# A change to a kernel

A Trainium2 kernel in Tile for eight cores. Each change is traced through the code before it is run; then its result is given, and at the end why.

## The inputs

From the reference program:

~~~python
D_MODEL = 2048
BATCH = 1
SEQ = 512
DEPTH = 1
N_META = 16
CHUNK = 128
PAD = CHUNK - N_META
A_HEADS = 8
A_DK = 64
A_DV = 2 * A_DK
Q_W = A_HEADS * 2 * A_DK
V_W = A_HEADS * A_DV
D_SSM = D_MODEL
S_HEADDIM = 64
S_HEADS = D_SSM // S_HEADDIM
S_GROUPS = 4
S_HPG = S_HEADS // S_GROUPS
S_STATE = 128
S_CONV = 4
CONV_DIM = D_SSM + 2 * S_GROUPS * S_STATE
SPLIT_SIZES = [Q_W, Q_W, V_W, V_W, D_SSM, CONV_DIM, S_HEADS, D_MODEL, D_MODEL]
P_IN = sum(SPLIT_SIZES)
SPLIT_IDX = [int(v) for v in np.cumsum(SPLIT_SIZES)[:-1]]
EPS = 1e-6
NEG = -1e30
kernel_name = 'hybrid_diffattn_ssd_gated_merge'
_first_inputs = setup_float32
_narrow_inputs = setup_float32
~~~

The reference program's inputs, by name, type and shape, before any split over the cores:

~~~text
x: bfloat16 [1, 512, 2048]
meta: bfloat16 [16, 2048]
norm_g: bfloat16 [1, 2048]
w_in: bfloat16 [1, 2048, 13344]
conv_w: bfloat16 [1, 4, 3072]
conv_b: bfloat16 [1, 3072]
dt_bias: bfloat16 [1, 32]
a_log: bfloat16 [1, 32]
d_skip: bfloat16 [1, 32]
ssm_norm_g: bfloat16 [1, 2048]
lam_q1: bfloat16 [1, 64]
lam_k1: bfloat16 [1, 64]
lam_q2: bfloat16 [1, 64]
lam_k2: bfloat16 [1, 64]
subln_g: bfloat16 [1, 128]
w_br_attn: bfloat16 [1, 1024, 2048]
w_br_ssm: bfloat16 [1, 2048, 2048]
w_out: bfloat16 [1, 2048, 2048]
final_g: bfloat16 [2048]
~~~

## The kernel

This version passes the check below.

~~~python
import math
import ml_dtypes
import numpy as np
import concourse.bass as bass
import concourse.tile as tile
from concourse import mybir
F32 = mybir.dt.float32
BF = mybir.dt.bfloat16
ACT = mybir.ActivationFunctionType
ALU = mybir.AluOpType
AX = mybir.AxisListType
D = 2048
KT = 16
NT = 4
M = 16
S = 512
L = S + M
EPS = 1e-6
GROUP = [list(range(8))]
CORES = ("core_a", "core_b", "hbm")
O_Q, O_K, O_V, O_G, O_Z = 0, 1024, 2048, 3072, 4096
O_XS, O_B, O_C, O_DT = 6144, 8192, 8704, 9216
O_MA, O_MS = 9248, 11296
def input_shard_spec():
    return {
        "w_br_attn": (None, None, CORES),
        "w_br_ssm": (None, None, CORES),
        "w_out": (None, None, CORES),
        "final_g": (CORES,),
        "ssm_norm_g": (None, CORES),
        "dt_bias": (None, CORES),
        "a_log": (None, CORES),
        "d_skip": (None, CORES),
    }
def _tables():
    i = np.arange(128)
    ident = np.eye(128, dtype=np.float32)
    tri_le = (i[:, None] <= i[None, :]).astype(np.float32)
    tri_gt = (i[:, None] > i[None, :]).astype(np.float32)
    neg = np.where(i[None, :] > i[:, None], np.float32(-1e30), np.float32(0))
    ones = np.ones((128, 128), np.float32)
    mm = np.zeros((128, 128), np.float32)
    mm[:M] = 1.0
    consts = np.concatenate([ident, tri_le, tri_gt, neg, ones, mm], axis=1).astype(ml_dtypes.bfloat16)
    j = np.arange(L)
    alibi = np.zeros((8, 2, L), np.float32)
    for h in range(8):
        s = 2.0 ** (-(h + 1))
        alibi[h, 0] = s * 128 * (j // 128)
        alibi[h, 1] = s * (j % 128)
    return consts, alibi.reshape(8, 2 * L).astype(ml_dtypes.bfloat16)
def kernel(tc, ins, outs):
    nc = tc.nc
    V, A, G, T, SY = nc.vector, nc.scalar, nc.gpsimd, nc.tensor, nc.sync
    consts_np, alibi_np = _tables()
    consts_d = nc.inline_tensor(consts_np, name="consts_tab")
    alibi_d = nc.inline_tensor(alibi_np, name="alibi_tab")
    pid = nc.partition_id()
    grp = pid // 2
    par = pid % 2
    x, w_in = ins["x"], ins["w_in"]
    out = outs[0]
    from contextlib import ExitStack
    with ExitStack() as es:
        cp = es.enter_context(tc.tile_pool(name="cp", bufs=1))
        wp = es.enter_context(tc.tile_pool(name="wp", bufs=2))
        pp = es.enter_context(tc.tile_pool(name="pp", bufs=2, space=bass.MemoryType.PSUM))
        pt = es.enter_context(tc.tile_pool(name="pt", bufs=2, space=bass.MemoryType.PSUM))
        ps = es.enter_context(tc.tile_pool(name="ps", bufs=2, space=bass.MemoryType.PSUM))
        pm = es.enter_context(tc.tile_pool(name="pm", bufs=1, space=bass.MemoryType.PSUM))
        py_ = es.enter_context(tc.tile_pool(name="py", bufs=1, space=bass.MemoryType.PSUM))
        kT = [cp.tile([128, L], BF, name=f"kT{m}") for m in range(2)]
        for m in range(2):
            G.memset(kT[m][64 * (1 - m):64 * (1 - m) + 64, :], 0.0)
        xall = cp.tile([128, NT, D], BF, name="xall")
        xt = [xall[:, t, :] for t in range(NT)]
        xflat = xall[:].rearrange("p t d -> p (t d)")
        xm_ = cp.tile([128, D], BF, name="xm", tag="w_ba")
        xm = xm_[0:M, :]
        identt = cp.tile([128, 128], BF, name="identt")
        ident = identt[:]
        con = cp.tile([128, 640], BF, name="con")
        tri_le, tri_gt = con[:, 0:128], con[:, 128:256]
        neg, ones, mmask = con[:, 256:384], con[:, 384:512], con[:, 512:513]
        rows = cp.tile([19, 128], BF, name="rows")
        rcv = cp.tile([5, 384], BF, name="rcv")
        cw, cb_ = ins["conv_w"], ins["conv_b"]
        xo = pid * 256
        bco = grp * 128 + par * 512
        def xload(t):
            SY.dma_start(out=xt[t], in_=x[0, t * 128:(t + 1) * 128, :])
        def wsrc(off, n, k0=0, k1=KT):
            return w_in[0, k0 * 128:k1 * 128, bass.ds(off, n)].rearrange("(k p) c -> p k c", p=128)
        def wload(t_, off, n, k0=0, k1=KT):
            SY.dma_start(out=t_[:, k0:k1, :], in_=wsrc(off, n, k0, k1))
        w_xs = cp.tile([128, KT, 256], BF, name="w_xs", tag="w_xs")
        w_bc = cp.tile([128, KT, 128], BF, name="w_bc")
        w_vd = cp.tile([128, KT, 132], BF, name="w_vd")
        w_kqz = cp.tile([128, 8448], BF, name="w_kqz")
        w_k = w_kqz[:, 0:2048].rearrange("p (k c) -> p k c", c=128)
        w_q = w_kqz[:, 2048:4096].rearrange("p (k c) -> p k c", c=128)
        w_z = w_kqz[:, 4096:8192].rearrange("p (k c) -> p k c", c=256)
        w_g = cp.tile([128, KT, 128], BF, name="w_g")
        w_m = cp.tile([128, KT, 512], BF, name="w_m", tag="w_m")
        dtb = cp.tile([128, 4], BF, name="dtb")
        alog = cp.tile([128, 4], BF, name="alog")
        dsk = cp.tile([128, 2], BF, name="dsk")
        lamv = cp.tile([128, 4, 64], BF, name="lamv")
        fg = cp.tile([128, 256], BF, name="fg")
        SY.dma_start(out=ident, in_=consts_d[:, 0:128])
        A.dma_start(out=rows[0:16, :], in_=ins["norm_g"][0, :].rearrange("(k c) -> k c", c=128))
        for h_ in range(2):
            SY.dma_start(out=xall[:, 0, h_ * 1024:(h_ + 1) * 1024], in_=x[0, 0:128, h_ * 1024:(h_ + 1) * 1024])
        xload(1)
        wload(w_xs, xo + O_XS, 256, 0, 8)
        wload(w_xs, xo + O_XS, 256, 8, 16)
        xload(2)
        A.dma_start(out=xm, in_=ins["meta"][:, :])
        xload(3)
        SY.dma_start(out=rcv[0:4, 0:256], in_=cw[0, :, bass.ds(xo, 256)])
        SY.dma_start(out=rcv[4:5, 0:256], in_=cb_[0:1, bass.ds(xo, 256)])
        SY.dma_start(out=rcv[0:4, 256:384], in_=cw[0, :, bass.ds(bco + 2048, 128)])
        SY.dma_start(out=rcv[4:5, 256:384], in_=cb_[0:1, bass.ds(bco + 2048, 128)])
        wload(w_bc, bco + O_B, 128)
        for m in range(2):
            o = 64 * (1 - m)
            SY.dma_start(out=kT[m][o:o + 2, :], in_=alibi_d[bass.ds(pid, 1), :].rearrange("o (a l) -> (o a) l", a=2))
        wload(w_k, pid * 128 + O_K, 128)
        wload(w_q, pid * 128 + O_Q, 128)
        A.dma_start(out=con[:], in_=consts_d[:, 128:768])
        SY.dma_start(out=w_vd[:, :, 0:128], in_=wsrc(pid * 128 + O_V, 128))
        SY.dma_start(out=w_vd[:, :, 128:132], in_=wsrc(pid * 4 + O_DT, 4))
        wload(w_g, pid * 128 + O_G, 128)
        SY.dma_start(out=dtb[:], in_=ins["dt_bias"][0:1, :].to_broadcast([128, 4]))
        SY.dma_start(out=alog[:], in_=ins["a_log"][0:1, :].to_broadcast([128, 4]))
        SY.dma_start(out=rows[16:18, :], in_=ins["ssm_norm_g"][0, :].rearrange("(k c) -> k c", c=128))
        SY.dma_start(out=rows[18:19, :], in_=ins["subln_g"][0:1, :])
        for i, n in enumerate(["lam_q1", "lam_q2", "lam_k1", "lam_k2"]):
            SY.dma_start(out=lamv[:, i, :], in_=ins[n][0:1, :].to_broadcast([128, 64]))
        for t in range(2):
            for hh in range(2):
                SY.dma_start(out=dsk[64 * hh:64 * hh + 64, t:t + 1], in_=ins["d_skip"][0:1, 2 * t + hh:2 * t + hh + 1].to_broadcast([64, 1]))
        gated = []
        def gdma(out, in_):
            gated.append(SY.dma_start(out=out, in_=in_))
        gdma(w_z, wsrc(pid * 256 + O_Z, 256))
        for i in range(0, KT, 8):
            gdma(out=w_m[:, i:i + 8, 0:256], in_=wsrc(pid * 256 + O_MA, 256, i, i + 8))
            gdma(out=w_m[:, i:i + 8, 256:512], in_=wsrc(pid * 256 + O_MS, 256, i, i + 8))
        w_o = cp.tile([128, 16, 256], BF, name="w_o")
        gdma(out=w_o[:], in_=ins["w_out"][0].rearrange("(k p) c -> p k c", p=128))
        gdma(out=fg[:], in_=ins["final_g"][:].unsqueeze(0).to_broadcast([128, 256]))
        xres = cp.tile([128, NT, 256], BF, name="xres")
        gdma(out=xres[:], in_=x[0, :, bass.ds(xo, 256)].rearrange("(t p) c -> p t c", p=128))
        w_ba = cp.tile([128, 8, 256], BF, name="w_ba", tag="w_ba")
        gdma(out=w_ba[:], in_=ins["w_br_attn"][0].rearrange("(k p) c -> p k c", p=128))
        w_bs = cp.tile([128, 16, 256], BF, name="w_bs", tag="w_xs")
        gdma(out=w_bs[:], in_=ins["w_br_ssm"][0].rearrange("(k p) c -> p k c", p=128))
        ssq = cp.tile([128, 5, 2], F32, name="ssq")
        G.memset(ssq[:], 0.0)
        epst = cp.tile([128, 1], F32, name="epst")
        G.memset(epst[:], EPS)
        nhalf = cp.tile([128, 16], F32, name="nhalf")
        G.memset(nhalf[:], -0.5)
        qT = [cp.tile([128, S], BF, name=f"qT{m}") for m in range(2)]
        raw = [cp.tile([128, 3 + L], BF, name=f"raw{i}") for i in range(3)]
        xdt = [cp.tile([128, 4, 128], BF, name=f"xdt{c}") for c in range(NT)]
        prb = [cp.tile([128, 4, 128], BF, name=f"prb{c}") for c in range(NT)]
        yg_all = [cp.tile([128, 8, 258], BF, name=f"yga{t}") for t in range(NT)]
        yg_mine = cp.tile([128, NT, 258], BF, name="yg_mine")
        oa_all = [cp.tile([128, 8, 128], BF, name=f"oaa{t}") for t in range(NT)]
        oa_mine = cp.tile([128, NT, 128], BF, name="oa_mine")
        bc_all = cp.tile([128, 8, L], BF, name="bc_all")
        bct = cp.tile([128, 2, L], BF, name="bct")
        mg_all = [xflat[:, 2048 * t:2048 * t + 2048].rearrange("p (r c f) -> p r c f", r=8, c=2) for t in range(NT)]
        mg_mine = cp.tile([128, NT, 2, 128], BF, name="mg_mine")
        f_all = [yg_all[t][:, :, 0:257] for t in range(NT)]
        f_mine = cp.tile([128, NT, 257], BF, name="f_mine")
        with tc.manual_schedule(engines={mybir.EngineType.PE, mybir.EngineType.Pool}):
            uT = cp.tile([128, KT, L], BF, name="uT", tag="uT")
            cols = cp.tile([128, 40], F32, name="cols")
            gcol = cols[:, 0:16]
            rstd = cp.tile([128, 5], F32, name="rstd")
            ms = cp.tile([128, 5], F32, name="ms")
            def sumsq(t, xa, P_):
                ja = cp.tile([128, D // 2], BF, name="ja", tag="junk")
                A.activation(ja[0:P_], xa[:, 0:1024], ACT.Square, scale=D ** -0.5, accum_out=ssq[0:P_, t, 0:1])
                jv = cp.tile([128, D // 2], BF, name="jv", tag="junkv")
                V.scalar_tensor_tensor(jv[0:P_], xa[:, 1024:], 1.0 / D, xa[:, 1024:], ALU.mult, ALU.mult, accum_out=ssq[0:P_, t, 1:2])
            def xtrans(t):
                o = M + t * 128
                for ka, kb, pool, tag in ((0, 5, pt, "pt"), (5, 11, ps, "ps"), (11, 16, pt, "pt")):
                    n = kb - ka
                    tp = pool.tile([128, n, 128], BF, name="tp", tag=tag)
                    for k in range(ka, kb):
                        T.transpose(tp[:, k - ka, :], xt[t][:, k * 128:(k + 1) * 128], ident)
                    if tag == "pt":
                        V.tensor_tensor(uT[:, ka:kb, o:o + 128], tp[:], gcol[:, ka:kb].unsqueeze(2).to_broadcast([128, n, 128]), ALU.mult)
                    else:
                        for k in range(ka, kb):
                            A.activation(uT[:, k, o:o + 128], tp[:, k - ka, :], ACT.Copy, scale=gcol[:, k:k + 1])
            pr = pm.tile([128, 64], BF, name="pr", tag="pm")
            T.transpose(pr[:, 0:16], rows[0:16, :], ident[0:16, 0:16])
            V.tensor_copy(cols[:, 0:16], pr[:, 0:16])
            for t in range(2):
                xtrans(t)
                sumsq(t, xt[t], 128)
            def mmrange(p, w, c0, a, b):
                for k in range(KT):
                    T.matmul(p[:, a:b], lhsT=w[:, k, c0:c0 + 128], rhs=uT[:, k, M + a:M + b], start=k == 0, stop=k == KT - 1)
            def mmmeta(p2, w, c0):
                for k in range(KT):
                    T.matmul(p2[:, 0:M], lhsT=w[:, k, c0:c0 + 128], rhs=uT[:, k, 0:M], start=k == 0, stop=k == KT - 1)
            pxs = [pp.tile([128, S], F32, name="p", tag="pp") for _ in range(2)]
            for i in range(2):
                mmrange(pxs[i], w_xs, i * 128, 0, 256)
                xtrans(2 + i)
                sumsq(2 + i, xt[2 + i], 128)
            tpm = pt.tile([128, 16, M], BF, name="tpm", tag="pt")
            for k in range(KT):
                T.transpose(tpm[:, k, :], xm[:, k * 128:(k + 1) * 128], ident[0:M, 0:M])
            V.tensor_tensor(uT[:, :, 0:M], tpm[:], gcol.unsqueeze(2).to_broadcast([128, 16, M]), ALU.mult)
            sumsq(4, xm, M)
            V.tensor_tensor(ms[:], ssq[:, :, 0], ssq[:, :, 1], ALU.add)
            A.activation(ms[:], ms[:], ACT.Sqrt, bias=epst[:])
            V.reciprocal(rstd[:], ms[:])
            dg = cp.tile([128, 5, 128], F32, name="dg", tag="junk")
            for t in range(5):
                V.tensor_scalar(dg[:, t, :], ident, rstd[:, t:t + 1], None, ALU.mult)
            onesf = cp.tile([128, 128], F32, name="onesf", tag="junkv")
            G.memset(onesf[:], 1.0)
            rsh = cp.tile([128, 5], F32, name="rsh")
            V.tensor_scalar_mul(rsh[:], rstd[:], 0.5)
            prc = pm.tile([128, 64], BF, name="prc", tag="pm")
            for i in range(3):
                T.transpose(prc[:, 6 * i:6 * i + 5], rcv[:, i * 128:(i + 1) * 128], ident[0:5, 0:5])
            hcv = cp.tile([128, 18], F32, name="hcv")
            V.tensor_scalar_mul(hcv[:].rearrange("p (i j) -> p i j", j=6)[:, :, 0:5], prc[:, 0:18].rearrange("p (i j) -> p i j", j=6)[:, :, 0:5], 0.5)
            def cwc(i, j):
                return hcv[:, 6 * i + j:6 * i + j + 1]
            for i in range(3):
                G.memset(raw[i][:, 0:3], 0.0)
            for m in range(2):
                o = 64 * (1 - m)
                G.memset(qT[m][o:o + 64, :], 0.0)
                G.memset(qT[m][o:o + 32, :], 1.0)
            for c in range(NT):
                G.memset(xdt[c][:], 0.0)
                G.memset(prb[c][:], 0.0)
            xsT = [cp.tile([128, L], BF, name=f"xsT{i}") for i in range(2)]
            bc_mine = cp.tile([128, L], BF, name="bc_mine")
            def conv(i, p, p2, dst):
                V.tensor_tensor(raw[i][:, 3 + M:], p, rb, ALU.mult)
                V.tensor_tensor(raw[i][:, 3:3 + M], p2[:, 0:M], rbm[:], ALU.mult)
                acc = wp.tile([128, L], F32, name="acc", tag="acc")
                A.activation(acc[:], raw[i][:, 3:], ACT.Identity, bias=cwc(i, 4), scale=cwc(i, 3))
                for j in (2, 1, 0):
                    V.scalar_tensor_tensor(acc[:], raw[i][:, j:j + L], cwc(i, j), acc[:], ALU.mult, ALU.add)
                th = wp.tile([128, L], BF, name="th", tag="th")
                A.activation(th[:], acc[:], ACT.Tanh)
                return V.scalar_tensor_tensor(dst[:], th[:], 1.0, acc[:], ALU.add, ALU.mult)
            def proj(w, c0, meta):
                p = pp.tile([128, S], F32, name="p", tag="pp")
                mmrange(p, w, c0, 0, S)
                if not meta:
                    return p
                p2 = pm.tile([128, 512], F32, name="p2", tag="pm")
                mmmeta(p2, w, c0)
                return p, p2
            pbc = ps.tile([128, 512], F32, name="pbc", tag="ps")
            mmrange(pbc, w_bc, 0, 0, S)
            pbc2 = pm.tile([128, 512], F32, name="pbc2", tag="pm")
            mmmeta(pbc2, w_bc, 0)
            for i in range(2):
                mmmeta(pbc2[:, 32 + 32 * i:64 + 32 * i], w_xs, i * 128)
            pb = py_.tile([128, 512], F32, name="pb", tag="py")
            T.matmul(pb[:], lhsT=onesf[:], rhs=dg[:, 0:4, :], start=True, stop=True)
            T.matmul(pbc2[:, 128:128 + M], lhsT=onesf[:], rhs=dg[:, 4, 0:M], start=True, stop=True)
            rb_ = cp.tile([128, S], F32, name="rb_")
            rb = rb_[:]
            rbm = cp.tile([128, M], F32, name="rbm")
            A.copy(rb, pb[:])
            V.tensor_copy(rbm[:], pbc2[:, 128:128 + M])
            bci = conv(2, pbc[:], pbc2, bc_mine)
            for g_ in gated:
                tc.add_manual_dep(g_.ins, bci.ins.name, mybir.DependencyInfo(mybir.DependencyClass.Sync, mybir.DependencyReason.DATA), reason="after bc")
            cc = es.enter_context(tc.collective(replica_groups=GROUP, shared_outs=[bc_all[:], *[y[:] for y in yg_all], *[o[:] for o in oa_all], *mg_all], sems=1 + 4 * NT))
            SB, SYG, SOA, SMG, SF = 0, 1, 1 + NT, 1 + 2 * NT, 1 + 3 * NT
            ib = cc.remote_dma_broadcast_einops(bc_all[:], bc_mine[:], remote_sem=cc.sems[SB], repeat="R p f -> S p R f")
            cc.wait_inc(cc.sems[SB], ib, acquire=[bc_all[:]])
            pq = ps.tile([128, S], F32, name="pq", tag="ps")
            mmrange(pq, w_q, 0, 0, S)
            mmmeta(pbc2[:, 96:128], w_k, 0)
            for m in range(2):
                sl = slice(64 * m, 64 * m + 64)
                V.scalar_tensor_tensor(qT[m][sl, :], pq[sl, :], 0.125, rb[sl, :], ALU.mult, ALU.mult)
            for i in range(2):
                mmrange(pxs[i], w_xs, i * 128, 256, 512)
                conv(i, pxs[i][:], pbc2[:, 32 + 32 * i:64 + 32 * i], xsT[i])
            pk = ps.tile([128, S], F32, name="pk", tag="ps")
            mmrange(pk, w_k, 0, 0, S)
            for m in range(2):
                sl = slice(64 * m, 64 * m + 64)
                V.tensor_tensor(kT[m][sl, 0:M], pbc2[sl, 96:96 + M], rbm[sl, :], ALU.mult)
                V.tensor_tensor(kT[m][sl, M:], pk[sl, :], rb[sl, :], ALU.mult)
            v = cp.tile([128, 5, 128], BF, name="v")
            dtr = cp.tile([128, 5, 4], F32, name="dtr")
            for b in range(5):
                p = ps.tile([128, 512], F32, name="pv", tag="ps")
                o = 0 if b == 0 else M + (b - 1) * 128
                for k in range(KT):
                    T.matmul(p[:, 0:132], lhsT=uT[:, k, o:o + 128], rhs=w_vd[:, k, :], start=k == 0, stop=k == KT - 1)
                rc = 4 if b == 0 else b - 1
                A.activation(v[:, b, :], p[:, 0:128], ACT.Copy, scale=rstd[:, rc:rc + 1])
                V.scalar_tensor_tensor(dtr[:, b, :], p[:, 128:132], rstd[:, rc:rc + 1], dtb[:], ALU.mult, ALU.add)
            prl = pm.tile([128, 64], BF, name="prl", tag="pm")
            T.transpose(prl[:, 0:19], rows[:, :], ident[0:19, 0:19])
            V.tensor_copy(cols[:, 16:19], prl[:, 16:19])
            shalf = cp.tile([128, 2], F32, name="shalf")
            V.tensor_scalar_mul(shalf[:], cols[:, 16:18], 0.5)
            sub4 = cp.tile([128, 1], F32, name="sub4")
            V.tensor_scalar_mul(sub4[:], cols[:, 18:19], 0.4)
            dskf = cp.tile([128, 2], F32, name="dskf")
            V.tensor_copy(dskf[:], dsk[:])
            lp = cp.tile([128, 2, 64], F32, name="lp")
            V.tensor_mul(lp[:], lamv[:, 0:2, :], lamv[:, 2:4, :])
            ld = cp.tile([128, 2], F32, name="ld")
            V.reduce_sum(ld[:], lp[:], axis=AX.X)
            A.activation(ld[:], ld[:], ACT.Exp)
            nlam = cp.tile([128, 1], F32, name="nlam")
            V.scalar_tensor_tensor(nlam[:], ld[:, 1:2], -0.2, ld[:, 0:1], ALU.add, ALU.subtract)
            g_sil = cp.tile([128, S], BF, name="g_sil")
            zy = cp.tile([128, 2, S], BF, name="zy", tag="junkv")
            gm = cp.tile([128, NT, 512], BF, name="gm", tag="junk")
            def silu_evac(p, dst):
                h_ = wp.tile([128, L], F32, name="zh", tag="acc")
                V.tensor_tensor(h_[:, 0:S], p[:], rb, ALU.mult)
                th_ = wp.tile([128, L], BF, name="zt", tag="th")
                A.activation(th_[:, 0:S], h_[:, 0:S], ACT.Tanh, scale=0.5)
                V.scalar_tensor_tensor(dst, th_[:, 0:S], 1.0, h_[:, 0:S], ALU.add, ALU.mult)
            def fillers():
                for w, c0, dst in ((w_g, 0, g_sil[:]), (w_z, 0, zy[:, 0, :]), (w_z, 128, zy[:, 1, :])):
                    p = pp.tile([128, S], F32, name="p", tag="pp")
                    for k in range(KT):
                        T.matmul(p[:], lhsT=w[:, k, c0:c0 + 128], rhs=uT[:, k, M:], start=k == 0, stop=k == KT - 1)
                        if k == KT - 1:
                            silu_evac(p, dst)
                        yield
                for t in range(NT):
                    p = pp.tile([128, S], F32, name="p", tag="pp")
                    for k in range(KT):
                        T.matmul(p[:], lhsT=uT[:, k, M + t * 128:M + (t + 1) * 128], rhs=w_m[:, k, :], start=k == 0, stop=k == KT - 1)
                        if k == KT - 1:
                            A.activation(gm[:, t, :], p[:], ACT.Tanh, scale=rsh[:, t:t + 1])
                        yield
            fgen = fillers()
            fcount = [0]
            def F(n):
                for _ in range(n):
                    if next(fgen, 0) == 0:
                        return
                    fcount[0] += 1
            oss = cp.tile([128, NT], F32, name="oss")
            osb = xflat[:, 6144:7168].bitcast(F32).rearrange("p (t c) -> p t c", t=NT)
            sa = cp.tile([128, 5, 4], F32, name="sa")
            A.activation(sa[:], dtr[:], ACT.Abs)
            A.activation(sa[:], sa[:], ACT.Exp, scale=-1.0)
            A.activation(sa[:], sa[:], ACT.Ln, bias=1.0)
            dt = cp.tile([128, 5, 4], F32, name="dt")
            V.scalar_tensor_tensor(dt[:], dtr[:], 0.0, sa[:], ALU.max, ALU.add)
            mmf = cp.tile([128, 1], F32, name="mmf")
            V.tensor_copy(mmf[:], mmask)
            V.tensor_scalar(dt[:, 0, :], dt[:, 0, :], mmf[:], None, ALU.mult)
            ea = cp.tile([128, 4], F32, name="ea")
            A.activation(ea[:], alog[:], ACT.Exp)
            dab = cp.tile([128, 5, 4], BF, name="dab")
            V.scalar_tensor_tensor(dab[:], dt[:], -1.0, ea[:].unsqueeze(1).to_broadcast([128, 5, 4]), ALU.mult, ALU.mult)
            tl = cp.tile([128, NT, 4, 128], BF, name="tl")
            for c in range(NT):
                (V if c < 2 else G).tensor_tensor(tl[:, c], tri_le.unsqueeze(1).to_broadcast([128, 4, 128]),
                                                  dab[:, c + 1, :].unsqueeze(2).to_broadcast([128, 4, 128]), ALU.mult)
            pd = pm.tile([128, 512], F32, name="pd", tag="pm")
            T.matmul(pd[:, 0:20], lhsT=tri_gt, rhs=dab[:], start=True, stop=True)
            T.matmul(pd[:, 32:52], lhsT=ones, rhs=dab[:], start=True, stop=True)
            dst_ = cp.tile([128, 5, 4], F32, name="dst_")
            A.activation(dst_[:], pd[:, 0:20], ACT.Exp)
            dec = cp.tile([128, 5, 4], F32, name="dec")
            A.activation(dec[:], pd[:, 32:52], ACT.Exp)
            dtd = cp.tile([128, 5, 4], F32, name="dtd")
            V.tensor_mul(dtd[:], dt[:], dst_[:])
            V.tensor_copy(bct[:], bc_all[:, bass.ds(grp * 2, 2), :])
            bT, cT = bct[:, 0, :], bct[:, 1, :]
            def chunk_off(c):
                return 0 if c == 0 else M + (c - 1) * 128
            stp = {}
            def tp(c):
                o = chunk_off(c)
                tpx = pt.tile([128, 3, 128], BF, name="tpx", tag="pt")
                T.transpose(tpx[:, 0, :], xsT[0][:, o:o + 128], ident)
                T.transpose(tpx[:, 1, :], xsT[1][:, o:o + 128], ident)
                T.transpose(tpx[:, 2, :], bT[:, o:o + 128], ident)
                xk = tpx[:, 0:2, :].rearrange("p t (h e) -> p (t h) e", h=2)
                if c < 4:
                    btok = wp.tile([128, 128], BF, name="btok")
                    A.copy(btok[:], tpx[:, 2, :])
                    xdec = wp.tile([128, 4, 64], BF, name="xdec")
                    V.tensor_tensor(xdec[:], xk, dtd[:, c, :].unsqueeze(2).to_broadcast([128, 4, 64]), ALU.mult)
                    stp[c] = (btok, xdec)
                if c > 0:
                    for hh in range(2):
                        V.tensor_tensor(xdt[c - 1][:, hh::2, hh * 64:hh * 64 + 64], tpx[:, 0:2, hh * 64:hh * 64 + 64],
                                        dt[:, c, hh::2].unsqueeze(2).to_broadcast([128, 2, 64]), ALU.mult)
            st_prev = [None]
            def pst(c):
                btok, xdec = stp[c]
                pst = pm.tile([128, 512], F32, name="pst", tag="pm")
                T.matmul(pst[:, 0:256], lhsT=btok[:], rhs=xdec[:], start=True, stop=True)
                st = wp.tile([128, 4, 64], F32, name="st")
                pv_ = pst[:, 0:256].rearrange("p (h e) -> p h e", h=4)
                if c == 0:
                    V.tensor_copy(st[:], pv_)
                else:
                    for h in range(4):
                        V.scalar_tensor_tensor(st[:, h, :], st_prev[0][:, h, :], dec[:, c, h:h + 1], pv_[:, h, :], ALU.mult, ALU.add)
                st_prev[0] = st
                for hh in range(2):
                    G.tensor_copy(prb[c][:, hh::2, hh * 64:hh * 64 + 64], st[:, hh::2, :])
            cst = {}
            def C(c):
                o = chunk_off(c)
                py = py_.tile([128, 512], F32, name="py", tag="py")
                T.matmul(py[:, 256:384], lhsT=bT[:, o:o + 128], rhs=cT[:, o:o + 128], start=True, stop=True)
                lce = wp.tile([128, 2, 4, 128], BF, name="lce")
                for j in range(2):
                    pg = ps.tile([128, 4, 128], F32, name="pg", tag="ps")
                    T.matmul(pg[:], lhsT=(tri_gt, ones)[j], rhs=tl[:, c - 1], start=True, stop=True)
                    A.activation(lce[:, j], pg[:], ACT.Exp)
                cbm = wp.tile([128, 128], BF, name="cbm")
                V.tensor_tensor(cbm[:], py[:, 256:384], tri_le, ALU.mult)
                V.tensor_tensor(lce[:, 0], lce[:, 0], cbm[:].unsqueeze(1).to_broadcast([128, 4, 128]), ALU.mult)
                V.tensor_tensor(lce[:, 1], lce[:, 1], cT[:, o:o + 128].unsqueeze(1).to_broadcast([128, 4, 128]), ALU.mult)
                cst[c] = (py, lce)
            def Y(c):
                o = chunk_off(c)
                py, lce = cst[c]
                lm, ce = lce[:, 0], lce[:, 1]
                for t in range(2):
                    n = 0
                    for h in (2 * t, 2 * t + 1):
                        T.matmul(py[:, t * 128:(t + 1) * 128], lhsT=xdt[c - 1][:, h, :], rhs=lm[:, h, :], start=n == 0, stop=False)
                        n += 1
                    for h in (2 * t, 2 * t + 1):
                        T.matmul(py[:, t * 128:(t + 1) * 128], lhsT=prb[c - 1][:, h, :], rhs=ce[:, h, :], start=False, stop=n == 3)
                        n += 1
                ysl = slice((c - 1) * 128, c * 128)
                yg = wp.tile([128, 2, 128], BF, name="yg")
                for t in range(2):
                    V.scalar_tensor_tensor(yg[:, t, :], xsT[t][:, o:o + 128], dskf[:, t:t + 1], py[:, t * 128:(t + 1) * 128], ALU.mult, ALU.add)
                V.tensor_tensor(yg[:], yg[:], zy[:, :, ysl], ALU.mult)
                sq = wp.tile([128, 2, 128], BF, name="sq")
                A.activation(sq[:], yg[:], ACT.Square, scale=0.5)
                for t in range(2):
                    V.tensor_scalar(yg_mine[:, c - 1, t * 128:(t + 1) * 128], yg[:, t, :], shalf[:, t:t + 1], None, ALU.mult)
                cst[c] = sq
            def Pq(c):
                t = c - 1
                sq = cst[c]
                pss = pm.tile([128, 512], F32, name="pss", tag="pm")
                for j in range(2):
                    T.matmul(pss[:, 0:1], lhsT=sq[:, j, :], rhs=ones[:, 0:1], start=j == 0, stop=j == 1)
                V.tensor_copy(yg_mine[:, t, 256:257], pss[:, 0:1])
                V.tensor_tensor(yg_mine[:, t, 257:258], pss[:, 0:1], yg_mine[:, t, 256:257], ALU.subtract)
                i1 = cc.remote_dma_broadcast_einops(yg_all[t][:], yg_mine[:, t], remote_sem=cc.sems[SYG + t], repeat="R p f -> S p R f")
                cc.wait_inc(cc.sems[SYG + t], i1, acquire=[yg_all[t][:]])
            aT = w_kqz[:, 0:2560].rearrange("p (b s) -> p b s", b=5)
            wbcf = w_bc[:].rearrange("p k c -> p (k c)")
            At = [w_kqz[:, 2560:3200], w_kqz[:, 3200:3840], wbcf[:, 0:640], wbcf[:, 640:1280]]
            At = [a_.rearrange("p (b s) -> p b s", b=5) for a_ in At]
            for i in range(NT):
                G.memset(At[i][:, 0, :], 0.0)
            oss = cp.tile([128, NT], F32, name="oss")
            om = cp.tile([128, NT], F32, name="om")
            orr = cp.tile([128, NT], F32, name="orr")
            osb_ = {}
            def Sc(i):
                w = min(M + 128 * (i + 1), 512)
                Sp = [ps.tile([128, 512], F32, name="Sp", tag="ps") for _ in range(2)]
                qs = slice(128 * i, 128 * i + 128)
                d0 = M + 128 * i
                last = i == NT - 1
                if last:
                    Sx = pm.tile([128, 512], F32, name="Sx", tag="pm")
                for m in range(2):
                    T.matmul(Sp[m][:, 0:w], lhsT=qT[m][:, qs], rhs=kT[m][:, 0:w], start=True, stop=False)
                    T.matmul(Sp[m][:, d0:w], lhsT=ident, rhs=neg[:, 0:w - d0], start=False, stop=True)
                    if last:
                        T.matmul(Sx[:, m * M:m * M + M], lhsT=qT[m][:, qs], rhs=kT[m][:, 512:L], start=True, stop=False)
                        T.matmul(Sx[:, m * M:m * M + M], lhsT=ident, rhs=neg[:, 128 - M:], start=False, stop=True)
                nm = wp.tile([128, 2], F32, name="nm")
                for m in range(2):
                    V.tensor_reduce(nm[:, m:m + 1], Sp[m][:, 0:w], axis=AX.X, op=ALU.max, negate=True)
                if last:
                    nm2 = wp.tile([128, 2], F32, name="nm2")
                    V.tensor_reduce(nm2[:], Sx[:, 0:2 * M].rearrange("p (m c) -> p m c", m=2), axis=AX.X, op=ALU.max, negate=True)
                    V.tensor_tensor(nm[:], nm[:], nm2[:], ALU.min)
                P = wp.tile([128, 2, L], BF, name="P")
                sm = wp.tile([128, 2], F32, name="sm")
                for m in range(2):
                    A.activation(P[:, m, 0:w], Sp[m][:, 0:w], ACT.Exp, bias=nm[:, m:m + 1], accum_out=sm[:, m:m + 1])
                if last:
                    sm2 = wp.tile([128, 2], F32, name="sm2")
                    for m in range(2):
                        A.activation(P[:, m, 512:L], Sx[:, m * M:m * M + M], ACT.Exp, bias=nm[:, m:m + 1], accum_out=sm2[:, m:m + 1])
                    V.tensor_add(sm[:], sm[:], sm2[:])
                r = wp.tile([128, 2], F32, name="r")
                V.reciprocal(r[:], sm[:])
                V.tensor_tensor(r[:, 1:2], r[:, 1:2], nlam[:], ALU.mult)
                wf = M + 128 * (i + 1)
                P1 = wp.tile([128, L], BF, name="P1", tag="th")
                V.tensor_scalar(P1[:, 0:wf], P[:, 1, 0:wf], r[:, 1:2], None, ALU.mult)
                V.scalar_tensor_tensor(At[i][:, 0, 0:M], P[:, 0, 0:M], r[:, 0:1], P1[:, 0:M], ALU.mult, ALU.add)
                V.scalar_tensor_tensor(At[i][:, 1:i + 2, :], P[:, 0, M:wf].rearrange("p (b c) -> p b c", c=128), r[:, 0:1],
                                       P1[:, M:wf].rearrange("p (b c) -> p b c", c=128), ALU.mult, ALU.add)
            def Tr(i):
                qs = slice(128 * i, 128 * i + 128)
                tpa = pt.tile([128, 5, 128], BF, name="tpa", tag="pt")
                for b in range(i + 2):
                    T.transpose(tpa[:, b, :], At[i][:, b, :], ident)
                A.copy(aT[:, 0:i + 2, qs], tpa[:, 0:i + 2, :])
            def O(i):
                qs = slice(128 * i, 128 * i + 128)
                po = pm.tile([128, 512], F32, name="po", tag="pm")
                for b in range(i + 2):
                    T.matmul(po[:, 0:128], lhsT=aT[:, b, qs], rhs=v[:, b, :], start=b == 0, stop=b == i + 1)
                osb = wp.tile([128, 128], F32, name="osb")
                V.tensor_copy(osb[:], po[:, 0:128])
                oj = wp.tile([128, 128], F32, name="oj")
                A.activation(oj[:], osb[:], ACT.Square, accum_out=oss[:, i:i + 1])
                V.tensor_scalar(om[:, i:i + 1], oss[:, i:i + 1], 1.0 / 128, EPS, ALU.mult, ALU.add)
                G.tensor_tensor(orr[:, i:i + 1], om[:, i:i + 1], nhalf[:, 0:1], ALU.pow)
                on = wp.tile([128, 128], BF, name="on")
                V.tensor_scalar(on[:], osb[:], orr[:, i:i + 1], None, ALU.mult)
                osb_[i] = on
            def N(i):
                tpo = pt.tile([128, 128], BF, name="tpo", tag="pt")
                T.transpose(tpo[:], osb_[i][:], ident)
                V.scalar_tensor_tensor(oa_mine[:, i], tpo[:], sub4[:], g_sil[:, i * 128:(i + 1) * 128], ALU.mult, ALU.mult)
                i2 = cc.remote_dma_broadcast_einops(oa_all[i][:], oa_mine[:, i], remote_sem=cc.sems[SOA + i], repeat="R p f -> S p R f")
                cc.wait_inc(cc.sems[SOA + i], i2, acquire=[oa_all[i][:]])
            Sc(0)
            F(6)
            tp(0)
            F(5)
            Sc(1)
            pst(0)
            tp(1)
            F(6)
            Tr(0)
            pst(1)
            tp(2)
            F(6)
            O(0)
            pst(2)
            tp(3)
            F(5)
            Tr(1)
            pst(3)
            tp(4)
            F(6)
            Sc(2)
            O(1)
            N(0)
            F(8)
            C(1)
            F(6)
            N(1)
            Tr(2)
            F(4)
            Y(1)
            O(2)
            F(6)
            Pq(1)
            C(2)
            F(6)
            N(2)
            Sc(3)
            Y(2)
            F(8)
            Pq(2)
            C(3)
            F(6)
            Tr(3)
            Y(3)
            F(5)
            O(3)
            Pq(3)
            C(4)
            F(6)
            N(3)
            Y(4)
            F(6)
            Pq(4)
            F(200)
            rgp = cp.tile([128, 4, 4], F32, name="rgp")
            fss = cp.tile([128, NT], F32, name="fss")
            mbs = {}
            def branch(t):
                ts_ = slice(t * 128, (t + 1) * 128)
                rg = wp.tile([128, 4], F32, name="rg")
                V.tensor_reduce(rg[:], yg_all[t][:, :, 256:258].rearrange("p (g r) f -> p g r f", r=2), axis=AX.XY, op=ALU.add)
                V.tensor_scalar(rg[:], rg[:], 1.0 / 512, EPS, ALU.mult, ALU.add)
                G.tensor_tensor(rgp[:, t], rg[:], nhalf[:, 0:4], ALU.pow)
                acc = wp.tile([128, 256], F32, name="sacc", tag="sacc")
                for gp in range(2):
                    py = ps.tile([128, 2, 256], F32, name="pys", tag="ps")
                    for gi in range(2):
                        for j in range(4):
                            r_ = 2 * (2 * gp + gi) + j // 2
                            c_ = j % 2
                            T.matmul(py[:, gi, :], lhsT=yg_all[t][:, r_, c_ * 128:(c_ + 1) * 128], rhs=w_bs[:, 2 * r_ + c_, :], start=j == 0, stop=j == 3)
                    for gi in range(2):
                        gq = 2 * gp + gi
                        sc = rgp[:, t, gq:gq + 1]
                        if gq == 0:
                            V.tensor_scalar(acc[:], py[:, gi, :], sc, None, ALU.mult)
                        else:
                            V.scalar_tensor_tensor(acc[:], py[:, gi, :], sc, acc[:], ALU.mult, ALU.add)
                pa = pp.tile([128, S], F32, name="p", tag="pp")
                for h in range(8):
                    T.matmul(pa[:, 0:256], lhsT=oa_all[t][:, h, :], rhs=w_ba[:, h, :], start=h == 0, stop=h == 7)
                ma = wp.tile([128, 256], F32, name="ma", tag="ma")
                V.scalar_tensor_tensor(ma[:], gm[:, t, 0:256], 1.0, pa[:, 0:256], ALU.add, ALU.mult)
                V.scalar_tensor_tensor(acc[:], gm[:, t, 256:512], 1.0, acc[:], ALU.add, ALU.mult)
                mb = wp.tile([128, 256], BF, name="mb")
                V.tensor_tensor(mb[:], acc[:], ma[:], ALU.add)
                mbs[t] = mb
            def mgsend(t):
                tpm2 = pt.tile([128, 2, 128], BF, name="tpm2", tag="pt")
                for c in range(2):
                    T.transpose(tpm2[:, c, :], mbs[t][:, c * 128:(c + 1) * 128], ident)
                A.activation(mg_mine[:, t], tpm2[:], ACT.Copy, scale=0.5)
                i3 = cc.remote_dma_broadcast_einops(mg_all[t], mg_mine[:, t], remote_sem=cc.sems[SMG + t], repeat="R p c f -> S p R c f")
                cc.wait_inc(cc.sems[SMG + t], i3, acquire=[mg_all[t]])
            def outproj(t):
                p = pp.tile([128, S], F32, name="p", tag="pp")
                T.matmul(p[:, 0:256], lhsT=ident, rhs=xres[:, t, :], start=True, stop=False)
                for k in range(16):
                    T.matmul(p[:, 0:256], lhsT=mg_all[t][:, k // 2, k % 2, :], rhs=w_o[:, k, :], start=False, stop=k == 15)
                hj = wp.tile([128, 256], F32, name="hj", tag="ma")
                A.activation(hj[:], p[:, 0:256], ACT.Square, accum_out=fss[:, t:t + 1])
                V.tensor_tensor(f_mine[:, t, 0:256], p[:, 0:256], fg[:], ALU.mult)
                V.tensor_copy(f_mine[:, t, 256:257], fss[:, t:t + 1])
                i4 = cc.remote_dma_broadcast_einops(f_all[t], f_mine[:, t], remote_sem=cc.sems[SF + t], repeat="R p f -> S p R f")
                cc.wait_inc(cc.sems[SF + t], i4, acquire=[f_all[t]])
            obs = cp.tile([128, NT, 8, 256], BF, name="obs", tag="uT")
            def final(t):
                tot = wp.tile([128, 1], F32, name="tot")
                V.reduce_sum(tot[:], f_all[t][:, :, 256], axis=AX.X)
                fr = wp.tile([128, 1], F32, name="fr")
                A.activation(tot[:], tot[:], ACT.Sqrt, bias=epst[:], scale=1.0 / D)
                V.reciprocal(fr[:], tot[:])
                ob = obs[:, t]
                if t < NT - 1:
                    V.tensor_scalar(ob, f_all[t][:, :, 0:256], fr[:], None, ALU.mult)
                    SY.dma_start(out=out[0, t * 128:(t + 1) * 128, :], in_=ob.rearrange("p r c -> p (r c)"))
                else:
                    V.tensor_scalar(ob[:, 0:5], f_all[t][:, 0:5, 0:256], fr[:], None, ALU.mult)
                    A.activation(ob[:, 5:8], f_all[t][:, 5:8, 0:256], ACT.Copy, scale=fr[:])
                    SY.dma_start(out=out[0, t * 128:(t + 1) * 128, 0:1280], in_=ob[:, 0:5].rearrange("p r c -> p (r c)"))
                    SY.dma_start(out=out[0, t * 128:(t + 1) * 128, 1280:], in_=ob[:, 5:8].rearrange("p r c -> p (r c)"))
            branch(0)
            branch(1)
            mgsend(0)
            branch(2)
            mgsend(1)
            branch(3)
            mgsend(2)
            outproj(0)
            mgsend(3)
            with tc.manual_schedule(engines={mybir.EngineType.DVE, mybir.EngineType.Activation, mybir.EngineType.SP}):
                outproj(1)
                final(0)
                outproj(2)
                final(1)
                outproj(3)
                final(2)
                final(3)
~~~

## The check

Each version is built for the chip and then run in the instruction-level simulator with its race detector on. The run must end, and the outputs must be finite and agree with the reference within bounds. A version can fail by a data race, a semaphore race, a deadlock, NaN or inf, wrong values, a read of memory that it has not written, or a refusal by the build. The simulator fills memory that was never written with NaN and refuses most reads of bytes that still belong to an earlier tile. Tile gives a tile its slot at its first write; tiles of one tag take their slots in the order in which the code first writes them, while other ready work may be reordered; a deadlock over slots is found when the kernel is built.

## Change 1, to the kernel above

~~~diff
--- before.py
+++ after.py
@@ -95,7 +95,8 @@
             SY.dma_start(out=t_[:, k0:k1, :], in_=wsrc(off, n, k0, k1))
         w_xs = cp.tile([128, KT, 256], BF, name="w_xs", tag="w_xs")
         w_bc = cp.tile([128, KT, 128], BF, name="w_bc")
-        w_vd = cp.tile([128, KT, 132], BF, name="w_vd")
+        w_v = cp.tile([128, KT, 128], BF, name="w_v")
+        w_dt = cp.tile([128, KT, 4], BF, name="w_dt")
         w_kqz = cp.tile([128, 8448], BF, name="w_kqz")
         w_k = w_kqz[:, 0:2048].rearrange("p (k c) -> p k c", c=128)
         w_q = w_kqz[:, 2048:4096].rearrange("p (k c) -> p k c", c=128)
@@ -125,11 +126,11 @@
         for m in range(2):
             o = 64 * (1 - m)
             SY.dma_start(out=kT[m][o:o + 2, :], in_=alibi_d[bass.ds(pid, 1), :].rearrange("o (a l) -> (o a) l", a=2))
+        wload(w_q, pid * 128 + O_Q, 128)
+        wload(w_dt, pid * 4 + O_DT, 4)
         wload(w_k, pid * 128 + O_K, 128)
-        wload(w_q, pid * 128 + O_Q, 128)
         A.dma_start(out=con[:], in_=consts_d[:, 128:768])
-        SY.dma_start(out=w_vd[:, :, 0:128], in_=wsrc(pid * 128 + O_V, 128))
-        SY.dma_start(out=w_vd[:, :, 128:132], in_=wsrc(pid * 4 + O_DT, 4))
+        wload(w_v, pid * 128 + O_V, 128)
         wload(w_g, pid * 128 + O_G, 128)
         SY.dma_start(out=dtb[:], in_=ins["dt_bias"][0:1, :].to_broadcast([128, 4]))
         SY.dma_start(out=alog[:], in_=ins["a_log"][0:1, :].to_broadcast([128, 4]))
@@ -255,7 +256,12 @@
                 acc = wp.tile([128, L], F32, name="acc", tag="acc")
                 A.activation(acc[:], raw[i][:, 3:], ACT.Identity, bias=cwc(i, 4), scale=cwc(i, 3))
                 for j in (2, 1, 0):
-                    V.scalar_tensor_tensor(acc[:], raw[i][:, j:j + L], cwc(i, j), acc[:], ALU.mult, ALU.add)
+                    if i == 2:
+                        V.scalar_tensor_tensor(acc[:], raw[i][:, j:j + L], cwc(i, j), acc[:], ALU.mult, ALU.add)
+                    else:
+                        tap = taps[:, (3 * i + j) % 2, :]
+                        A.activation(tap, raw[i][:, j:j + L], ACT.Copy, scale=cwc(i, j))
+                        G.tensor_tensor(acc[:], acc[:], tap, ALU.add)
                 th = wp.tile([128, L], BF, name="th", tag="th")
                 A.activation(th[:], acc[:], ACT.Tanh)
                 return V.scalar_tensor_tensor(dst[:], th[:], 1.0, acc[:], ALU.add, ALU.mult)
@@ -290,10 +296,33 @@
             cc.wait_inc(cc.sems[SB], ib, acquire=[bc_all[:]])
             pq = ps.tile([128, S], F32, name="pq", tag="ps")
             mmrange(pq, w_q, 0, 0, S)
+            pdt = py_.tile([128, 512], F32, name="pdt", tag="py")
+            for b in range(5):
+                o = 0 if b == 0 else M + (b - 1) * 128
+                for k in range(KT):
+                    T.matmul(pdt[:, 4 * b:4 * b + 4], lhsT=uT[:, k, o:o + 128], rhs=w_dt[:, k, :], start=k == 0, stop=k == KT - 1)
+            dtr = cp.tile([128, 5, 4], F32, name="dtr")
+            V.scalar_tensor_tensor(dtr[:, 0, :], pdt[:, 0:4], rstd[:, 4:5], dtb[:], ALU.mult, ALU.add)
+            V.tensor_tensor(dtr[:, 1:5, :], pdt[:, 4:20].rearrange("p (b c) -> p b c", c=4), rstd[:, 0:4].unsqueeze(2).to_broadcast([128, 4, 4]), ALU.mult)
+            V.tensor_tensor(dtr[:, 1:5, :], dtr[:, 1:5, :], dtb[:].unsqueeze(1).to_broadcast([128, 4, 4]), ALU.add)
             mmmeta(pbc2[:, 96:128], w_k, 0)
             for m in range(2):
                 sl = slice(64 * m, 64 * m + 64)
                 V.scalar_tensor_tensor(qT[m][sl, :], pq[sl, :], 0.125, rb[sl, :], ALU.mult, ALU.mult)
+            sa = cp.tile([128, 5, 4], F32, name="sa")
+            A.activation(sa[:], dtr[:], ACT.Abs)
+            A.activation(sa[:], sa[:], ACT.Exp, scale=-1.0)
+            A.activation(sa[:], sa[:], ACT.Ln, bias=1.0)
+            dt = cp.tile([128, 5, 4], F32, name="dt")
+            V.scalar_tensor_tensor(dt[:], dtr[:], 0.0, sa[:], ALU.max, ALU.add)
+            mmf = cp.tile([128, 1], F32, name="mmf")
+            V.tensor_copy(mmf[:], mmask)
+            V.tensor_scalar(dt[:, 0, :], dt[:, 0, :], mmf[:], None, ALU.mult)
+            ea = cp.tile([128, 4], F32, name="ea")
+            A.activation(ea[:], alog[:], ACT.Exp)
+            dab = cp.tile([128, 5, 4], BF, name="dab")
+            V.scalar_tensor_tensor(dab[:], dt[:], -1.0, ea[:].unsqueeze(1).to_broadcast([128, 5, 4]), ALU.mult, ALU.mult)
+            taps = cp.tile([128, 2, L], F32, name="taps", tag="junk")
             for i in range(2):
                 mmrange(pxs[i], w_xs, i * 128, 256, 512)
                 conv(i, pxs[i][:], pbc2[:, 32 + 32 * i:64 + 32 * i], xsT[i])
@@ -304,15 +333,6 @@
                 V.tensor_tensor(kT[m][sl, 0:M], pbc2[sl, 96:96 + M], rbm[sl, :], ALU.mult)
                 V.tensor_tensor(kT[m][sl, M:], pk[sl, :], rb[sl, :], ALU.mult)
             v = cp.tile([128, 5, 128], BF, name="v")
-            dtr = cp.tile([128, 5, 4], F32, name="dtr")
-            for b in range(5):
-                p = ps.tile([128, 512], F32, name="pv", tag="ps")
-                o = 0 if b == 0 else M + (b - 1) * 128
-                for k in range(KT):
-                    T.matmul(p[:, 0:132], lhsT=uT[:, k, o:o + 128], rhs=w_vd[:, k, :], start=k == 0, stop=k == KT - 1)
-                rc = 4 if b == 0 else b - 1
-                A.activation(v[:, b, :], p[:, 0:128], ACT.Copy, scale=rstd[:, rc:rc + 1])
-                V.scalar_tensor_tensor(dtr[:, b, :], p[:, 128:132], rstd[:, rc:rc + 1], dtb[:], ALU.mult, ALU.add)
             prl = pm.tile([128, 64], BF, name="prl", tag="pm")
             T.transpose(prl[:, 0:19], rows[:, :], ident[0:19, 0:19])
             V.tensor_copy(cols[:, 16:19], prl[:, 16:19])
@@ -339,6 +359,16 @@
                 A.activation(th_[:, 0:S], h_[:, 0:S], ACT.Tanh, scale=0.5)
                 V.scalar_tensor_tensor(dst, th_[:, 0:S], 1.0, h_[:, 0:S], ALU.add, ALU.mult)
             def fillers():
+                for b in range(5):
+                    p = pp.tile([128, S], F32, name="p", tag="pp")
+                    o = 0 if b == 0 else M + (b - 1) * 128
+                    for k in range(KT):
+                        T.matmul(p[:, 0:128], lhsT=uT[:, k, o:o + 128], rhs=w_v[:, k, :], start=k == 0, stop=k == KT - 1)
+                        if k == KT - 1:
+                            rc = 4 if b == 0 else b - 1
+                            A.activation(v[:, b, :], p[:, 0:128], ACT.Copy, scale=rstd[:, rc:rc + 1])
+                        if k % 4 == 3:
+                            yield
                 for w, c0, dst in ((w_g, 0, g_sil[:]), (w_z, 0, zy[:, 0, :]), (w_z, 128, zy[:, 1, :])):
                     p = pp.tile([128, S], F32, name="p", tag="pp")
                     for k in range(KT):
@@ -362,19 +392,6 @@
                     fcount[0] += 1
             oss = cp.tile([128, NT], F32, name="oss")
             osb = xflat[:, 6144:7168].bitcast(F32).rearrange("p (t c) -> p t c", t=NT)
-            sa = cp.tile([128, 5, 4], F32, name="sa")
-            A.activation(sa[:], dtr[:], ACT.Abs)
-            A.activation(sa[:], sa[:], ACT.Exp, scale=-1.0)
-            A.activation(sa[:], sa[:], ACT.Ln, bias=1.0)
-            dt = cp.tile([128, 5, 4], F32, name="dt")
-            V.scalar_tensor_tensor(dt[:], dtr[:], 0.0, sa[:], ALU.max, ALU.add)
-            mmf = cp.tile([128, 1], F32, name="mmf")
-            V.tensor_copy(mmf[:], mmask)
-            V.tensor_scalar(dt[:, 0, :], dt[:, 0, :], mmf[:], None, ALU.mult)
-            ea = cp.tile([128, 4], F32, name="ea")
-            A.activation(ea[:], alog[:], ACT.Exp)
-            dab = cp.tile([128, 5, 4], BF, name="dab")
-            V.scalar_tensor_tensor(dab[:], dt[:], -1.0, ea[:].unsqueeze(1).to_broadcast([128, 5, 4]), ALU.mult, ALU.mult)
             tl = cp.tile([128, NT, 4, 128], BF, name="tl")
             for c in range(NT):
                 (V if c < 2 else G).tensor_tensor(tl[:, c], tri_le.unsqueeze(1).to_broadcast([128, 4, 128]),
@@ -547,69 +564,72 @@
                 V.scalar_tensor_tensor(oa_mine[:, i], tpo[:], sub4[:], g_sil[:, i * 128:(i + 1) * 128], ALU.mult, ALU.mult)
                 i2 = cc.remote_dma_broadcast_einops(oa_all[i][:], oa_mine[:, i], remote_sem=cc.sems[SOA + i], repeat="R p f -> S p R f")
                 cc.wait_inc(cc.sems[SOA + i], i2, acquire=[oa_all[i][:]])
+            rgp = cp.tile([128, 4, 4], F32, name="rgp")
+            def RG(t):
+                rg = wp.tile([128, 4], F32, name="rg")
+                V.tensor_reduce(rg[:], yg_all[t][:, :, 256:258].rearrange("p (g r) f -> p g r f", r=2), axis=AX.XY, op=ALU.add)
+                V.tensor_scalar(rg[:], rg[:], 1.0 / 512, EPS, ALU.mult, ALU.add)
+                G.tensor_tensor(rgp[:, t], rg[:], nhalf[:, 0:4], ALU.pow)
             Sc(0)
-            F(6)
+            F(12)
             tp(0)
-            F(5)
+            F(7)
             Sc(1)
             pst(0)
             tp(1)
-            F(6)
+            F(7)
             Tr(0)
             pst(1)
             tp(2)
-            F(6)
+            F(7)
             O(0)
             pst(2)
             tp(3)
-            F(5)
+            F(7)
             Tr(1)
             pst(3)
             tp(4)
-            F(6)
+            F(7)
             Sc(2)
             O(1)
             N(0)
             F(8)
             C(1)
-            F(6)
+            F(8)
             N(1)
             Tr(2)
-            F(4)
+            F(6)
             Y(1)
             O(2)
             F(6)
             Pq(1)
             C(2)
-            F(6)
+            F(7)
             N(2)
             Sc(3)
             Y(2)
             F(8)
             Pq(2)
             C(3)
-            F(6)
+            F(7)
             Tr(3)
             Y(3)
-            F(5)
+            F(6)
             O(3)
             Pq(3)
             C(4)
+            RG(0)
             F(6)
             N(3)
             Y(4)
             F(6)
             Pq(4)
+            RG(1)
             F(200)
-            rgp = cp.tile([128, 4, 4], F32, name="rgp")
             fss = cp.tile([128, NT], F32, name="fss")
             mbs = {}
             def branch(t):
                 ts_ = slice(t * 128, (t + 1) * 128)
-                rg = wp.tile([128, 4], F32, name="rg")
-                V.tensor_reduce(rg[:], yg_all[t][:, :, 256:258].rearrange("p (g r) f -> p g r f", r=2), axis=AX.XY, op=ALU.add)
-                V.tensor_scalar(rg[:], rg[:], 1.0 / 512, EPS, ALU.mult, ALU.add)
-                G.tensor_tensor(rgp[:, t], rg[:], nhalf[:, 0:4], ALU.pow)
                 acc = wp.tile([128, 256], F32, name="sacc", tag="sacc")
                 for gp in range(2):
                     py = ps.tile([128, 2, 256], F32, name="pys", tag="ps")
@@ -668,16 +688,18 @@
                     A.activation(ob[:, 5:8], f_all[t][:, 5:8, 0:256], ACT.Copy, scale=fr[:])
                     SY.dma_start(out=out[0, t * 128:(t + 1) * 128, 0:1280], in_=ob[:, 0:5].rearrange("p r c -> p (r c)"))
                     SY.dma_start(out=out[0, t * 128:(t + 1) * 128, 1280:], in_=ob[:, 5:8].rearrange("p r c -> p (r c)"))
-            branch(0)
-            branch(1)
-            mgsend(0)
-            branch(2)
-            mgsend(1)
-            branch(3)
-            mgsend(2)
-            outproj(0)
-            mgsend(3)
             with tc.manual_schedule(engines={mybir.EngineType.DVE, mybir.EngineType.Activation, mybir.EngineType.SP}):
+                branch(0)
+                RG(2)
+                branch(1)
+                RG(3)
+                mgsend(0)
+                branch(2)
+                mgsend(1)
+                branch(3)
+                mgsend(2)
+                outproj(0)
+                mgsend(3)
                 outproj(1)
                 final(0)
                 outproj(2)
~~~

### Trace

1. The diff, hunk by hunk.
- `w_vd` becomes `w_v` [128,16,128] and `w_dt` [128,16,4].
- The `SY` loads become `w_q`, `w_dt`, `w_k`, then `w_v`.
- `conv`: for i of 0 and 1, an ACT product goes into `taps`, then a Pool add into `acc`.
- New PSUM tile `pdt` (tag `py`); the `dtr` arithmetic and the `sa`/`dt`/`dab` chain move up; `taps` takes tag `junk`.
- The `pv` loop goes; v is made in `fillers()` in `pp` tiles, with 20 extra yields.
- `RG(t)` is taken out of `branch`; the F counts change; RG(0) and RG(1) move up.
- All `branch`, `mgsend` and `outproj(0)` calls move into the DVE/ACT/SP manual block.

2. Weights. `w_vd` took 16*132*2 = 4224 B; `w_v` takes 4096 and `w_dt` 128, the same sum. `wload(w_dt, pid * 4 + O_DT, 4)` has the old source and shape [128,16,4]. No reader of `w_vd` remains: the new matmuls name `w_dt` and `w_v`, both fully loaded.

3. Space. Tag `junk` held ja 2048, dg 2560, gm 4096; taps is 2*528*4 = 4224, so the slot grows by 128 B.
The cp tiles add up to about 182,540 B. The largest parts are xall 16384, w_kqz 16896, w_m 16384, uT 16896, yg_all 16512, bc_all 8448, and w_xs, w_o and oa_all at 8192 each.
One set of wp slots is about 14,300 B, twice that 28,600. The total is near 211,150 B; rounding small tiles to 32 B adds about 1,050 B, giving 212,200.
The Trainium skill puts the usable part at about 208 KiB, 212,992 B. The added 128 B fits, narrowly, with some 650 B left on this tally.

4. Is `taps` defined and free when used? `conv(2)` runs before `taps` exists, but takes `if i == 2`, which never names it. Junk first writes run ja five times, dg, taps, gm. The last dg readers are the `pb` and `pbc2[:, 128:128 + M]` matmuls, issued on PE before taps. gm is first written at a late filler, after the Pool adds of conv(1). No circular wait arises.

5. Tap halves: i=0 gives j=2→0, 1→1, 0→0; i=1 gives 5%2=1, 0, 1. The third product overwrites half 0, which the first add reads; both are accesses of one tile, so the WAR edge is tracked. Each half is fully written before its add.
Pool reads and writes SBUF fp32 only, all from partition 0, so each Q7 core touches its own partitions in successive adds. ACT Copy with a [128,1] `scale` is a normal operand. The sum is the same in fp32, up to rounding of the product.

6. `pdt`: `py` has one buffer. pb is released by `A.copy(rb, pb[:])`; pdt is then written, and py of C(1) comes after the `dtr` reads.
Five groups share the bank: b=0 columns 0:4, b=2 columns 8:12, b=4 columns 16:20. Could a later `start` damage an earlier group? It clears the has_written bits, not the data, and each group ends before the next opens. The PSUM text of the Trainium skill supports this. The reads follow all five groups in program order, and Tile serializes same-bank pairs of two engines within a tensor.

7. `dtr` values: row 0 uses `rstd[:, 4:5]`; rows 1..4 use `rstd[:, 0:4]` broadcast, so b uses b-1 as the old `rc` did. Each VectorE op has one PSUM input. Rows 16..127 of block 0 are still masked by `mmf`. The moved chain reads alog and con, whose DMAs stand far above.

8. `pbc2` stays in pm while pdt uses py, so no slot conflict arises. Its 96:128 group still ends before the kT reads. pxs also keeps its two pp buffers until conv(0) and conv(1); the first v tile waits for a release that needs nothing from fillers.

9. Does v exist before O? Five blocks of four yields: v[b] is done at step 4(b+1), all at 20. Totals: F(12)=12, then 19, 26, 33. O(0) comes after 33, so all of v is written.
g_sil finishes at 20+16 = 36. Continuing with 40 and 47, N(0) comes after 47.
zy finishes at 20+48 = 68. Then F(8)=55, F(8)=63, F(6)=69, and Y(1) follows at 69. This is the tight one: one step to spare, and the `silu_evac` of step 68 is emitted before that yield.
gm ends at 132, which F(200) drains before branch. `next(fgen, 0)` yields None, and None == 0 is false, so the counting is sound.

10. Aliases: At sits on w_kqz 2560:3840 (old w_q) and on w_bc; aT on 0:2560. The last w_k and w_q readers are the pk, pq and meta matmuls, before these writes. `w_v` and `w_dt` lie apart, and w_z starts at 4096.

11. RG. RG(0) comes after C(4) and needs yg_all[0], sent in Pq(1) on every core; RG(1) comes after Pq(4) and needs Pq(2). Could the Pool pow block a send that a peer needs? Every required send stands earlier in the same program on all cores, so no cycle forms. Inside the block RG(2) precedes branch(2) and RG(3) precedes branch(3); branch(0) and branch(1) find `rgp[:, t]` already written.

12. f_all aliases yg_all across cores. A peer's f send for t needs every core's mgsend(t), which needs mb, which needs both the matmul reads of yg_all[t] and `rgp[:, t]`. So the RG(t) read still ends before the overwrite.

13. Manual order: DVE and ACT now follow the code, as PE and Pool already did. With two wp buffers, mb0 and mb1 are written, mgsend(0) reads mb0, then branch(2) reuses its slot; mgsend(1) likewise frees mb1 before branch(3). ma and hj share a tag, and each is consumed before its slot returns. Sequential order satisfies all slots. The body of `wait_inc` is not printed; the semaphore indices and counts are unchanged.

14. Weighing: no fault was found. The riskiest new accesses are zy in Y(1), closed by the 69 ≥ 68 count ending in `F(6)`, and the moved yg_all reads, closed by `rgp[:, t]` feeding `mb`. The space tally is near the limit but grows only 128 B. The version is expected to pass.

Verdict before the run: it passes the check (chance of passing: 83 in 100).

### Result

The version passed the check.

## Why change 1 passed

A near version read memory that it had not written, or went out of bounds:

~~~text
concourse.bass_interp.WorkerFailure: Worker process crashed during simulation: 1 (exit code 1), 2 (exit code 1), 3 (exit code 1), 4 (exit code 1), 5 (exit code 1), 6 (exit code 1), 7 (exit code 1), 8 (exit code 1)
Worker 1 raised RuntimeError: Attempt to read data for sbuf tensor zy_771 (id: 104) accessed memory that's potentially conflicting with
- jv_391 (line 189, id: 71)
- jv_413 (line 189, id: 73)
~~~

From that version to this one:

~~~diff
--- before.py
+++ after.py
@@ -572,23 +572,23 @@
                 G.tensor_tensor(rgp[:, t], rg[:], nhalf[:, 0:4], ALU.pow)
             Sc(0)
-            F(10)
+            F(12)
             tp(0)
-            F(5)
+            F(7)
             Sc(1)
             pst(0)
             tp(1)
-            F(6)
+            F(7)
             Tr(0)
             pst(1)
             tp(2)
-            F(6)
+            F(7)
             O(0)
             pst(2)
             tp(3)
-            F(5)
+            F(7)
             Tr(1)
             pst(3)
             tp(4)
-            F(6)
+            F(7)
             Sc(2)
             O(1)
@@ -596,8 +596,8 @@
             F(8)
             C(1)
-            F(6)
+            F(8)
             N(1)
             Tr(2)
-            F(4)
+            F(6)
             Y(1)
             O(2)
@@ -605,5 +605,5 @@
             Pq(1)
             C(2)
-            F(6)
+            F(7)
             N(2)
             Sc(3)
@@ -612,8 +612,8 @@
             Pq(2)
             C(3)
-            F(6)
+            F(7)
             Tr(3)
             Y(3)
-            F(5)
+            F(6)
             O(3)
             Pq(3)
~~~

The place most easily broken is `Y(1)`, which multiplies by `zy[:, :, ysl]`. Both halves of `zy` are written only by `silu_evac` inside `fillers()`, and only as often as `F(n)` has called `next(fgen, 0)`. The change puts 20 yields for v first, so w_g ends at step 36, `zy[:, 0, :]` at 52 and `zy[:, 1, :]` at 68. Before `Y(1)` the counts are 12+7+7+7+7+7+8+8+6 = 69, one call beyond 68.

The near version counts 10+5+6+6+5+6+8+6+4 = 56. There `zy[:, 0, :]` is written and `zy[:, 1, :]` is not. `zy` has tag `junkv`, after the `jv` tiles of 2048 bytes and `onesf` of 512. Bytes 1024 to 2047 of `zy` therefore still belong to `jv`, and the message names `zy_771` against `jv_391` and `jv_413`. The first hunk adds 9 calls and the second 4; 65 or 60 would still fall short of 68.

The deciding rule comes from the code and the message: the simulator lets most reads of a tile through only in bytes written under its own name, the read of `zy` in `Y(1)` among them, and a Python generator writes them only when it has been advanced. Before the change `fillers()` reached `zy[:, 1, :]` at step 48, and the old counts summed to 52 at `Y(1)`, which protected the read there.

On a chip. No chip run of this version is shown, and a pass in the simulator leaves that open.

The trace in hindsight. The forecast was right. Step 9 decided it: it ran the counts to 69 against 68 and called the margin one step; the near version's run, at 56, shows that a count short of 68 fails, though it does not test 68 itself. Step 14 names this read among the riskiest.

Step 3's sums hold, its margin only roughly: its cp sum of about 182,540 B is that of the version before the change, so about 212,800 less 212,200 less the added 128 leaves about 500, somewhat less than its "some 650 B". Not exact: step 7, "Each VectorE op has one PSUM input"; the last `dtr` add reads only `dtr` and `dtb`, so it has none, and nothing turns on this because the limit is at most one. The other counts hold when recounted: 20, 36, 68, 132 and the totals 33, 47 and 69.

The pass settles the doubts about the space total and the `junk` slot for this build. Step 13 rests on a `wait_inc` body that is not printed.

To carry over. When work is added to the front of a generator whose steps are counted by calls such as `F(n)`, recount the running total at every reader of what the generator writes, here `v`, `g_sil`, both halves of `zy` and `gm`, and compare it with the step of that write.
